# A change to a kernel

A Trainium2 kernel in raw Bass. Each change is traced through the code before it is run; then its result is given, and at the end why.

## The inputs

From the reference program:

~~~python
D_MODEL = 1024
BATCH = 1
SEQ = 1024
DEPTH = 2
DEC_BATCH = 8
DEC_SEQ = 1
PAST_LEN = 1024
PAGE_SIZE = 128
N_MIXERS = 2
N_CONV_LAYERS = (DEPTH + 1) // 2
N_ATTN_LAYERS = DEPTH // 2
CONV_WIDTH = 31
N_HEADS = 16
N_KV_HEADS = 4
HEAD_DIM = D_MODEL // N_HEADS
GROUP = N_HEADS // N_KV_HEADS
ROT_DIM = HEAD_DIM // 4
ROPE_THETA = 500000.0
WINDOW = 128
BLOCK = 128
D_FF = 11 * D_MODEL // 4
FFN_CONV_WIDTH = 3
EPS = 1e-6
kernel_name = "hybrid_conformer_conv_swa_sink_convffn_step"
_drawn_inputs = setup_inputs
def setup_inputs(seed: int = 0) -> dict:
    key = jax.random.key(seed)
    ks = jax.random.split(key, 26)
    def nrm(k, shape, scale=1.0):
        return jax.random.normal(k, shape, jnp.float32) * scale
    buf = min(WINDOW, PAST_LEN)
    qkv_w = (N_HEADS + 2 * N_KV_HEADS) * HEAD_DIM
    return {
        "x_prompt": nrm(ks[0], (BATCH, SEQ, D_MODEL)),
        "x_sample": nrm(ks[1], (DEC_BATCH, DEC_SEQ, D_MODEL)),
        "state_conv": nrm(ks[2], (N_CONV_LAYERS, DEC_BATCH, CONV_WIDTH - 1, D_MODEL), 0.5),
        "cache_k": nrm(ks[3], (N_ATTN_LAYERS, DEC_BATCH, buf, N_KV_HEADS, HEAD_DIM)),
        "cache_v": nrm(ks[4], (N_ATTN_LAYERS, DEC_BATCH, buf, N_KV_HEADS, HEAD_DIM)),
        "state_ffn": nrm(ks[5], (DEPTH, DEC_BATCH, FFN_CONV_WIDTH - 1, D_FF)),
        "norm_mix": 1.0 + nrm(ks[6], (DEPTH, D_MODEL), 0.01),
        "norm_ffn": 1.0 + nrm(ks[7], (DEPTH, D_MODEL), 0.01),
        "norm_final": 1.0 + nrm(ks[8], (D_MODEL,), 0.01),
        "conv_w_pw1": nrm(ks[9], (N_CONV_LAYERS, D_MODEL, 2 * D_MODEL), D_MODEL ** -0.5),
        "conv_b_pw1": nrm(ks[10], (N_CONV_LAYERS, 2 * D_MODEL), 0.01),
        "conv_w_dw": nrm(ks[11], (N_CONV_LAYERS, CONV_WIDTH, D_MODEL), CONV_WIDTH ** -0.5),
        "conv_b_dw": nrm(ks[12], (N_CONV_LAYERS, D_MODEL), 0.01),
        "conv_ln_g": 1.0 + nrm(ks[13], (N_CONV_LAYERS, D_MODEL), 0.01),
        "conv_ln_b": nrm(ks[14], (N_CONV_LAYERS, D_MODEL), 0.01),
        "conv_w_pw2": nrm(ks[15], (N_CONV_LAYERS, D_MODEL, D_MODEL), D_MODEL ** -0.5),
        "conv_b_pw2": nrm(ks[16], (N_CONV_LAYERS, D_MODEL), 0.01),
        "attn_w_qkv": nrm(ks[17], (N_ATTN_LAYERS, D_MODEL, qkv_w), D_MODEL ** -0.5),
        "attn_sinks": nrm(ks[18], (N_ATTN_LAYERS, N_HEADS), 0.5),
        "attn_w_o": nrm(ks[19], (N_ATTN_LAYERS, N_HEADS * HEAD_DIM, D_MODEL), (N_HEADS * HEAD_DIM) ** -0.5),
        "ffn_w_in": nrm(ks[20], (DEPTH, D_MODEL, 2 * D_FF), D_MODEL ** -0.5),
        "ffn_w_dw": nrm(ks[21], (DEPTH, FFN_CONV_WIDTH, D_FF), FFN_CONV_WIDTH ** -0.5),
        "ffn_b_dw": nrm(ks[22], (DEPTH, D_FF), 0.01),
        "ffn_w_down": nrm(ks[23], (DEPTH, D_FF, D_MODEL), D_FF ** -0.5),
    }
def setup_inputs(seed=0):
    import zlib
    import numpy as np
    out = dict(_drawn_inputs(seed))
    spreads = {}
    factors = {'norm_mix': 4.711,
     'norm_ffn': 5.08,
     'norm_final': 34.863,
     'conv_b_pw1': 5.357,
     'conv_b_dw': 4.128,
     'conv_ln_g': 7.02,
     'conv_ln_b': 8.0,
     'conv_b_pw2': 4.699,
     'attn_sinks': 64.0,
     'ffn_b_dw': 8.0}
    for name, (base, spread) in spreads.items():
        noise = np.random.default_rng([zlib.crc32(name.encode()), seed]).standard_normal(out[name].shape)
        drawn = base * np.exp(spread * noise) if base else spread * noise
        out[name] = __import__('jax').numpy.asarray(drawn.astype(out[name].dtype))
    for name, factor in factors.items():
        out[name] = (out[name] * factor).astype(out[name].dtype)
    return out
~~~

## The kernel

This version passes the check below. Parts that the changes do not touch are left out, as marked.

~~~python
from contextlib import ExitStack, contextmanager
import numpy as np
import concourse.bass as bass
from concourse import mybir
F32 = mybir.dt.float32
F32R = mybir.dt.float32r
ALU = mybir.AluOpType
ACT = mybir.ActivationFunctionType
AX = mybir.AxisListType.X
P = 128
D = 1024
KT = D // P
SEQ = 1024
NS = 8
T = SEQ + NS
NCH = 3
CH = T // NCH
BANK = 512
NB = SEQ // P
F = 2816
FT = F // P
# ... lines 22 to 27 left out
HD = 64
GROUP = 4
# ... lines 30 to 32 left out
WIN = 128
EPS = 1e-6
SCALE = HD ** -0.5
# ... lines 36 to 39 left out
R_MIX, R_FFN, R_FIN, R_B1, R_DW, R_BDW, R_LNG, R_LNB, R_B2 = 0, 2, 4, 5, 7, 38, 39, 40, 41
# ... lines 41 to 68 left out
class Count:
    def __init__(self):
        self.n, self.turn = 0, 0
    def up(self):
        self.n += 1
        return 1
    def next(self, by=1):
        self.n += by
        return self.at()
    def at(self, back=0):
        assert self.n - back > 0, "no wait is for less than one signal"
        return self.turn + (self.n - back)
    def due(self, back=0):
        return self.n - back > 0
@contextmanager
def turns(eng, first, last, counts):
    start = {c: c.n for c in counts}
    with eng.Fori(first, last) as i:
        for c, per in counts.items():
            c.turn = (i - first) * per if first else i * per
        yield i
        for c, per in counts.items():
            assert c.n - start[c] == per, (c.n - start[c], per)
    for c, per in counts.items():
        c.turn, c.n = 0, start[c] + per * (last - first)
def build(nc, a):
    ctx = ExitStack()
    with ctx:
        def sb(name, shape, dt=F32, stack=ctx):
            return stack.enter_context(nc.sbuf_tensor(name, shape, dt))
        def sem(name):
            return ctx.enter_context(nc.semaphore(name))
        X = sb("X", [P, KT, T])
        W = sb("W", [P, 2, 2, D], F32R)
        RAW = sb("RAW", [P, 2, D])
# ... lines 104 to 106 left out
        TOK = sb("TOK", [P, 4, NB + 1])
# ... lines 108 to 110 left out
        EPSC = sb("EPSC", [P, 1])
        SMALL = sb("SMALL", [P, 2, 7, GROUP])
# ... lines 113 to 119 left out
        WK = sb("WK", [P, 9, WKP])
        GKEEP = sb("GKEEP", [P, 2, FT, 2 + NS])
# ... lines 122 to 127 left out
        with ExitStack() as s:
            CONV = sb("CONV", [P, KT, T], F32, s)
        with ExitStack() as s:
            MID = sb("MID", [P, 2, 2, T], F32R, s)
        with ExitStack() as s:
            YOUT = sb("YOUT", [P, NB, D], F32, s)
        QA = sb("QA", [P, 2, GROUP, T])
        with ExitStack() as s:
            H = sb("H", [P, 2, KT, T], F32R, s)
# ... lines 137 to 143 left out
        PS = ctx.enter_context(nc.psum_tensor("PS", [P, 8, BANK], F32))
        IDENT, ONES, PERM = (CST[:, c:c + P] for c in (C_ID, C_ONE, C_PERM))
        SEL = CST[:, C_SEL:C_SEL + NS]
        RS, ACC = WK[:, 0, 0:T], WK[:, 1, 0:T]
        SQ = [WK[:, 2, 0:T], WK[:, 3, 0:T]]
# ... lines 149 to 152 left out
        def par(m, r):
            if isinstance(m, int):
                return PAR[:, m, r:r + 1]
            return PAR[:, bass.ds(m, 1), r:r + 1].rearrange("p a b -> p (a b)")
# ... lines 157 to 160 left out
        def tile(t, m, lo=0, hi=T):
            if isinstance(m, int):
                return t[:, m, lo:hi]
            return t[:, bass.ds(m, 1), lo:hi].rearrange("p a b -> p (a b)")
        def htile(part, m):
            if isinstance(m, int):
                return H[:, part, m, :]
            return H[:, part, bass.ds(m, 1), :].rearrange("p a b -> p (a b)")
# ... lines 169 to 171 left out
        s_tab = sem("tables_loaded")
        s_cache = sem("cache_loaded")
# ... lines 174 to 178 left out
        s_tr = sem("transposed")
        s_trr = sem("transpose_taken")
        s_mm = sem("dense_done")
        s_pr = sem("dense_taken")
        s_sq = sem("square_ready")
        s_acc = sem("accumulated")
        s_hh = sem("h_hi_ready")
        s_h = sem("h_ready")
        s_sum = sem("sums_done")
        s_root = sem("roots_ready")
        s_rec = sem("token_scale_ready")
# ... lines 190 to 192 left out
        s_v = sem("dve_own")
# ... lines 194 to 200 left out
        s_gh = sem("glu_hi")
        s_gs = sem("glu_split")
        s_diag = sem("tap_diagonals_ready")
# ... lines 204 to 209 stand in the diff
        s_t2 = sem("last_tap")
        s_gc = sem("gate_conv")
        s_silu = sem("silu_ready")
# ... lines 213 to 215 left out
        s_heads = sem("heads_ready")
        s_kvh = sem("kv_hi")
        s_kv = sem("kv_ready")
# ... lines 219 to 232 left out
        s_small = sem("small_values")
        s_svx = sem("sample_scores_shifted")
        s_sm = sem("sample_mm")
# ... lines 236 to 241 stand in the diff
        w_pw2 = a["conv_w_pw2"][0].rearrange(up, p=P)
        w_qkv = a["attn_w_qkv"][0].rearrange(up, p=P)
        w_in = [a["ffn_w_in"][l].rearrange(up, p=P) for l in range(2)]
        w_dn = [a["ffn_w_down"][l].rearrange("(t p) n -> p t n", p=P) for l in range(2)]
# ... lines 246 to 252 stand in the diff
        STORES = 23
        block = ctx.enter_context(nc.Block())
        @block.sync
        def _(sp):
            ready = Count()
            n = [0]
            def load(src_halves, slot):
                if n[0] >= 2:
                    sp.wait_ge(s_w, ready.at(1))
                n[0] += 1
                for h, src in enumerate(src_halves):
                    dst = RAW[h * HD:(h + 1) * HD, slot, :]
                    dst = dst.rearrange("p (k n) -> p k n", k=src.shape[-2])
                    sp.dma_start(dst, src).then_inc(s_raw[slot], 16)
# ... lines 267 to 292 left out
            with turns(sp, 1, KT, {ready: 2}) as i:
                load(halves(w_pw1, i * P), 0)
                load(halves(w_pw1, i * P + D), 1)
            with turns(sp, 0, KT // 2, {ready: 2}) as i:
# ... lines 297 to 299 left out
            vcol, kcol = (NH + NKV) * HD, NH * HD
            for j, col in enumerate([vcol, vcol + P, kcol, kcol + P]):
                load(halves(w_qkv, col), j % 2)
# ... lines 303 to 308 stand in the diff
                    for b in range(2):
                        dst = RAW[h * HD:(h + 1) * HD, slot, b * BANK:(b + 1) * BANK]
                        sp.dma_start(dst.rearrange("p (g n) -> p g n", g=GROUP),
                                     w_o[h, :, b, :, bass.ds(m * P, P)]).then_inc(s_raw[slot], 8 * 2)
                ready.n += 1
            with turns(sp, 0, KT // 2, {ready: 2}) as i:
                wo(i * 2, 0)
# ... lines 316 to 324 stand in the diff
            sp.wait_ge(s_st, 16 * STORES)
        @block.gpsimd
        def _(pool):
            started, ready, hi = Count(), Count(), Count()
            raw = [Count(), Count()]
            def split(slot, per, free):
# ... lines 331 to 337 left out
                nc.gpsimd.tensor_tensor(W[:, slot, 1, :], RAW[:, slot, :],
                                                  W[:, slot, 0, :].bitcast(F32), ALU.subtract).then_inc(s_w, ready.up())
# ... lines 340 to 347 left out
            def add_conv(i):
# ... lines 349 to 351 left out
                nc.gpsimd.tensor_tensor(ACC, ACC, tile(CONV, i), ALU.add).then_inc(s_cs, 1)
# ... lines 353 to 357 left out
            with turns(pool, 3, KT, {started: 2, ready: 2, hi: 2, raw[0]: 32, raw[1]: 32, tt: 1}) as i:
                split(0, 32, True)
                split(1, 32, True)
                add_conv(i - 2)
# ... lines 362 to 367 stand in the diff
            for u, (n, p, hf) in enumerate(UNITS):
                pool.wait_ge(s_pd, u + 1)
                nc.gpsimd.tensor_tensor(PX[:, hf], PX[:, hf],
                                        SMALL[:, hf, 6, :].unsqueeze(2).broadcast_to((P, GROUP, 2 * P)),
                                        ALU.mult).then_inc(s_pn, 1)
# ... lines 373 to 375 left out
        def attention_dve(dve):
# ... lines 377 to 383 left out
            v.memset(KR[:, :, :, 0:P].bitcast(F32), 0.0).then_inc(s_kv, own.up())
            v.memset(VR[:, :, 0, :].bitcast(F32), 0.0).then_inc(s_kv, own.up())
# ... lines 386 to 451 left out
            def wide(x):
# ... lines 453 to 494 left out
            for p in range(2):
                for hf in range(2):
                    rows, h0 = slice(hf * HD, (hf + 1) * HD), (2 * p + hf) * GROUP
                    src = PS[rows, 1, p * P:(p + 1) * P].rearrange("p (b h) -> p h b", b=NS)[:, h0:h0 + GROUP, :]
# ... lines 499 to 502 left out
        def _(dve):
            own = Count()
            tr, trr = Count(), Count()
            mm, pr = Count(), Count()
            sq, acc = Count(), Count()
            hh, h = Count(), Count()
            sums, root, rec, bc, bcr = (Count() for _ in range(5))
# ... lines 510 to 512 left out
            def split_lo(m, x, gain=None):
                dve.wait_ge(s_hh, hh.next())
                if gain is None:
                    v.tensor_tensor(htile(1, m), x, htile(0, m).bitcast(F32), ALU.subtract).then_inc(s_h, h.up())
                else:
                    v.scalar_tensor_tensor(htile(1, m), x, gain, htile(0, m).bitcast(F32),
                                                 ALU.mult, ALU.subtract).then_inc(s_h, h.up())
            def split_x(row):
                with turns(dve, 0, KT, {hh: 1, h: 1}) as m:
                    split_lo(m, tile(X, m), par(m, row))
            def add_square(o):
                dve.wait_ge(s_sq, sq.next())
                dve.wait_ge(s_acc, acc.at())
                v.tensor_tensor(ACC, ACC, SQ[o], ALU.add).then_inc(s_acc, acc.up())
            def clear_acc():
                if sums.due():
                    dve.wait_ge(s_sum, sums.at())
                v.memset(ACC, 0.0).then_inc(s_acc, acc.up())
            def token_scale():
                dve.wait_ge(s_root, root.next())
                v.reciprocal(TOK[:, 2, :], TOK[:, 1, :]).then_inc(s_rec, rec.up())
            def norm_scale():
# ... lines 535 to 537 left out
                v.tensor_copy(RS[:, 0:SEQ].rearrange("p (c n) -> p c n", c=2), PS[:, 6:8, :]).then_inc(s_bcr, bcr.up())
                dve.wait_ge(s_bc, bc.next())
                v.tensor_copy(RS[:, SEQ:T], PS[:, 6, 0:NS]).then_inc(s_bcr, bcr.up())
                dve.wait_ge(s_bcr, bcr.at())
            def x_add(m, s, bias=None):
                dve.wait_ge(s_mm, mm.next())
                x = chunks(tile(X, m))
                if bias is None:
# ... lines 546 to 551 stand in the diff
            dve.wait_ge(s_tr, tr.next())
            v.tensor_copy(FPAR[:, 0:12, :].rearrange("p m r -> p (m r)"), PS[:, 5, 0:12 * 2 * NFR])
            v.tensor_copy(FPAR[:, 12:FT, :].rearrange("p m r -> p (m r)"), PS[:, 6, 0:10 * 2 * NFR])
            v.tensor_copy(X[:, :, SEQ:T], PS[:, 7, 0:KT * NS].rearrange("p (m n) -> p m n", m=KT))
            v.tensor_scalar(NSINK[:, :], PS[:, 7, 64:64 + NH], -1.0, None, ALU.mult).then_inc(s_acc, acc.up())
            v.tensor_scalar(SINKC[:, 1:2], SINKC[:, 0:1], -1.0, None, ALU.mult)
            v.tensor_copy(PAR[:, :, :].rearrange("p m r -> p (m r)"), PS[:, 0, 0:KT * NPAR]).then_inc(s_trr, trr.up())
            v.tensor_copy(HISTORY.rearrange("p (a n) -> p a n", a=4), PS[:, 1:5, 0:2 * NS * HIST]).then_inc(s_trr, trr.up())
            clear_acc()
            with turns(dve, 0, KT // 2, {tr: 2, trr: 2, sq: 2, acc: 2}) as i:
                for o in range(2):
                    dve.wait_ge(s_tr, tr.next())
                    x = X[:, bass.ds(i * 2 + o, 1), 0:SEQ].rearrange("p a (c n) -> p (a c) n", c=2)
                    v.tensor_copy(x, PS[:, 2 * o:2 * o + 2, :]).then_inc(s_trr, trr.up())
# ... lines 566 to 634 left out
            dve.wait_ge(s_sum, sums.next())
            v.tensor_scalar(chunks(MU), side(0), 1.0 / D, None, ALU.mult).then_inc(s_v, own.up())
            dve.wait_ge(s_v, own.at())
            cen = Count()
            with turns(dve, 0, KT, {cen: 1}) as i:
                c = tile(CONV, i)
# ... lines 641 to 668 stand in the diff
                dve.wait_ge(s_v, own.at())
                def gate(s, f, adds=()):
                    dve.wait_ge(s_mm, mm.next())
                    if t2.due():
                        dve.wait_ge(s_t2, t2.at())
                    v.tensor_tensor(chunks(GB[:, 2:2 + T]), side(s), chunks(RS), ALU.mult).then_inc(s_pr, pr.up())
                    dve.wait_ge(s_t2, t2.next())
                    t = TT[:, 0:SEQ]
                    v.scalar_tensor_tensor(t, GB[:, 1:1 + SEQ], fpar(f, base + FR_W + 1), t, ALU.mult, ALU.add).then_inc(s_v, own.up())
                    if 0 in adds:
                        x_add(0, 1)
                    dve.wait_ge(s_v, own.at())
                    v.scalar_tensor_tensor(t, GB[:, 0:SEQ], fpar(f, base + FR_W), t, ALU.mult, ALU.add).then_inc(s_v, own.up())
                    if 1 in adds:
                        x_add(1, 0)
                    dve.wait_ge(s_v, own.at())
                    t = TT[:, SEQ:T]
                    st = fpar(f, base + FR_ST, 2 * NS).rearrange("p (b j) -> p j b", j=2)
                    v.scalar_tensor_tensor(t, st[:, 1, :], fpar(f, base + FR_W + 1), t, ALU.mult, ALU.add).then_inc(s_v, own.up())
                    dve.wait_ge(s_v, own.at())
                    v.scalar_tensor_tensor(t, st[:, 0, :], fpar(f, base + FR_W), t, ALU.mult, ALU.add).then_inc(s_gc, gc.up())
                def value(s, q):
                    dve.wait_ge(s_silu, silu.next())
                    dve.wait_ge(s_mm, mm.next())
                    if mh.due():
                        dve.wait_ge(s_mh, mh.at())
                    dve.wait_ge(s_v, own.at())
                    v.tensor_tensor(chunks(MM), side(s), chunks(TT), ALU.mult).then_inc(s_pr, pr.up())
                    dve.wait_ge(s_pr, pr.at())
                    v.tensor_tensor(MM, MM, RS, ALU.mult).then_inc(s_m, m_.up())
                    dve.wait_ge(s_mh, mh.next())
                    v.tensor_tensor(MID[:, q, 1, :], MM, MID[:, q, 0, :].bitcast(F32), ALU.subtract).then_inc(s_mid, mid.up())
# ... lines 701 to 704 left out
                with turns(dve, 1, FT // 2, {mm: 12, pr: 12, t2: 2, own: 6, gc: 2, silu: 2, m_: 2, mh: 2, mid: 2}) as i:
                    gate(0, i * 2, adds=(0, 1))
                    for m in range(2, KT):
                        x_add(m, (m + 1) % 2)
# ... lines 709 to 723 stand in the diff
                v.tensor_tensor(chunks(WK[:, 4 + j, 0:T]), side(j), chunks(RS), ALU.mult).then_inc(s_pr, pr.up())
            dve.wait_ge(s_tab, 16)
            v.tensor_tensor(COS, COS, RS, ALU.mult).then_inc(s_v, own.up())
            dve.wait_ge(s_v, own.at())
            v.tensor_tensor(SIN, SIN, RS, ALU.mult).then_inc(s_v, own.up())
            dve.wait_ge(s_v, own.at())
            def raw_heads(s, t):
                dve.wait_ge(s_mm, mm.next())
                if heads.due():
                    dve.wait_ge(s_heads, heads.at())
                v.tensor_copy(chunks(WK[:, 1 + t % 2, 0:T]), side(s)).then_inc(s_pr, pr.up())
            def turn_heads(s, t):
                R = WK[:, 1 + t % 2, 0:T]
                T1 = WK[:, 3, 0:T]
                if heads.due():
                    dve.wait_ge(s_heads, heads.at())
                dve.wait_ge(s_pr, pr.at())
                v.tensor_tensor(T1, R, COS, ALU.mult).then_inc(s_v, own.up())
                dve.wait_ge(s_mm, mm.next())
                dve.wait_ge(s_v, own.at())
                v.tensor_tensor(chunks(R), side(s), chunks(SIN), ALU.mult).then_inc(s_pr, pr.up())
                dve.wait_ge(s_pr, pr.at())
                if t < 2:
                    v.tensor_tensor(WK[:, K_TILE[t], 0:T], T1, R, ALU.add).then_inc(s_heads, heads.up())
# ... lines 748 to 751 left out
                for o in range(2):
                    src = slice(o * HD, (o + 1) * HD)
                    v.tensor_tensor(QA[rows, j // 2, 2 * (q % 2) + o, :], T1[src, :], R[src, :], ALU.add).then_inc(s_heads, heads.up())
# ... lines 755 to 760 left out
            turn_heads(1, KT + 1)
            assert heads.n == HEADS
            attention_dve(dve)
# ... lines 764 to 793 stand in the diff
        @block.scalar
        def _(act):
            sc_ = nc.scalar
            act.dma_start(CST[:, :], a["const_small"]).then_inc(s_const, 16)
            r = lambda k, n=1: WK[k:k + n, 0, 0:D]
            rows = [(r(R_MIX, 2), a["norm_mix"]), (r(R_FFN, 2), a["norm_ffn"]),
                    (r(R_FIN), a["norm_final"].rearrange("(a n) -> a n", a=1)),
                    (r(R_B1, 2), a["conv_b_pw1"].rearrange("a (b n) -> (a b) n", b=2)),
                    (r(R_DW, CW), a["conv_w_dw"][0]), (r(R_BDW), a["conv_b_dw"]), (r(R_LNG), a["conv_ln_g"]),
                    (r(R_LNB), a["conv_ln_b"]), (r(R_B2), a["conv_b_pw2"]),
# ... lines 804 to 820 left out
            act.dma_start(a["new_conv_sample"][0, :, 0:HIST - 1, :], a["state_conv"][0, :, 1:HIST, :]).then_inc(s_st, 16)
            act.dma_start(a["new_ffn_sample"][:, :, 0, :], a["state_ffn"][:, :, 1, :]).then_inc(s_st, 16)
            for new, old in (("new_k_sample", "cache_k"), ("new_v_sample", "cache_v")):
                act.dma_start(a[new][0, :, 0:WIN - 1].rearrange("b w j d -> b (w j d)"),
                              a[old][0, :, 1:WIN].rearrange("b w j d -> b (w j d)")).then_inc(s_st, 16)
            own = Count()
            trr, pr, sq, acc = Count(), Count(), Count(), Count()
            hh, h, sums, root = Count(), Count(), Count(), Count()
            F_ = sc_.activation
            def square(src, dst, reader_back=1):
                act.wait_ge(s_acc, acc.at(reader_back))
                acc.n += 1
                F_(dst, src, ACT.Square).then_inc(s_sq, sq.up())
            def roots():
                act.wait_ge(s_sum, sums.next())
                F_(TOK[:, 1, 0:NB], PS[:, 6, 0:NB], ACT.Sqrt, scale=1.0 / D, bias=EPSC[:, :])
                F_(TOK[0:NS, 1, NB:NB + 1], PS[0:NS, 6, NB:NB + 1], ACT.Sqrt, scale=1.0 / D,
                   bias=EPSC[0:NS, :]).then_inc(s_root, root.up())
# ... lines 839 to 850 stand in the diff
                for o in range(2):
                    act.wait_ge(s_trr, trr.next())
                    square(tile(X, i * 2 + o), SQ[o])
            split_x(R_MIX)
            roots()
            sig, glu, tap0, gh, diag, td = (Count() for _ in range(6))
            def diagonals(i, D_, first):
                for k in range(D_.shape[2]):
                    F_(D_[:, 0, k, :], IDENT, ACT.Identity, scale=par(i, R_DW + CW - NT + first + k))
                    lo = TAPLO[:, bass.ds(i, 1), first + k:first + k + 1].rearrange("p a b -> p (a b)")
# ... lines 861 to 865 left out
            F_(TAPHI, PAR[:, :, R_DW + CW - NT:R_DW + CW], ACT.Copy).then_inc(s_taphi, 1)
            act.wait_ge(s_taplo, 1)
            diagonals(0, DIAGA, 0)
            def conv_act(i):
# ... lines 870 to 872 left out
                F_(GSPLIT[:, 0, 0:WKC], GL[:, 0:WKC], ACT.Copy).then_inc(s_gh, gh.up())
                F_(tile(CKEEP, i, 0, HIST + NS), GL[:, SEQ:WKC], ACT.Copy)
                F_(tile(CONV, i, 0, SEQ), GL[:, 0:SEQ], ACT.Identity, scale=par(i, R_DW), bias=par(i, R_BDW)).then_inc(s_tap0, tap0.up())
# ... lines 876 to 881 left out
            acc.n += 1
            sums.n += 1
            cen, sqd = Count(), Count()
            for m in range(KT):
                act.wait_ge(s_conv, cen.next())
                if m >= 2:
                    act.wait_ge(s_sqd, sqd.next())
                F_(LNSQ[m % 2], tile(CONV, m), ACT.Square).then_inc(s_sq, sq.up())
            act.wait_ge(s_sqd, sqd.next(2))
            F_(chunks(RS), PS[:, 0:3, 0:CH], ACT.Sqrt, scale=1.0 / D, bias=EPSC[:, :]).then_inc(s_root, root.up())
# ... lines 892 to 911 stand in the diff
                    act.wait_ge(s_pr, pr.next())
                    F_(tile(GKEEP[:, l], f, 0, 2 + NS), GB[:, SEQ:2 + T], ACT.Copy)
                    F_(TT, GB[:, 2:2 + T], ACT.Identity, scale=fpar(f, base + FR_W + 2), bias=fpar(f, base + FR_B)).then_inc(s_t2, t2.up())
                    act.wait_ge(s_gc, gc.next())
                    F_(TT, TT, ACT.Silu).then_inc(s_silu, silu.up())
                def value(q):
                    pr.n += 1
                    act.wait_ge(s_m, m_.next())
                    F_(MID[:, q, 0, :], MM, ACT.Copy).then_inc(s_mh, mh.up())
# ... lines 921 to 924 left out
                with turns(act, 1, FT // 2, {pr: 12, t2: 2, gc: 2, silu: 2, m_: 2, mh: 2}) as i:
                    gate(i * 2)
                    pr.n += KT
# ... lines 928 to 956 stand in the diff
                if n > 0:
                    act.wait_ge(s_sc, 4 * (n - 1) + 2 * p + 2)
                F_(QS[:, p, 0, :].rearrange("p (g n) -> p g n", g=GROUP), QA[:, p, :, n * P:(n + 1) * P], ACT.Copy).then_inc(s_qh, qh.up())
            def exps(n, p, hf):
                j = 2 * p + hf
                act.wait_ge(s_nm, nm.next(2))
                for g in range(GROUP):
                    F_(PX[:, hf, g, :], PS[:, 2 * hf + g // 2, (g % 2) * 256:(g % 2 + 1) * 256], ACT.Exp,
                       scale=SCALE, bias=SMALL[:, hf, 1, g:g + 1], accum_out=SMALL[:, hf, 3, g:g + 1])
                F_(SMALL[:, hf, 4, :], SMALL[:, hf, 2, :], ACT.Exp).then_inc(s_ex, ex.up())
# ... lines 967 to 970 left out
            for u, (n, p, hf) in enumerate(UNITS):
                act.wait_ge(s_pt, pt.next())
                F_(PT[:, 0], PS[:, 4:6, :], ACT.Copy).then_inc(s_pth, pth.up())
# ... lines 974 to 979 left out
                F_(QA[rows_, p, :, n * P:(n + 1) * P],
                          PS[rows_, 6 + hf, :].rearrange("p (g n) -> p g n", g=GROUP), ACT.Copy).then_inc(s_ov, ov.up())
            sa = Count()
            act.wait_ge(s_svx, 1)
            ss = WK[0:NH, 7, 0:D + NS]
            F_(WK[0:NH, 6, 400:408], WK[0:NH, 6, 392:400], ACT.Exp, bias=SINKC[:, 0:1])
            F_(ss, ss, ACT.Exp).then_inc(s_sa, sa.up())
            act.wait_ge(s_sv, 5)
            qt = QA[:, :, :, :].rearrange("p a g n -> p (a g) n")
# ... lines 989 to 1003 stand in the diff
                act.dma_start(a["new_ffn_prompt"][l, 0], GROWS[l][0:2, 0:F]).then_inc(s_st, 16)
                act.dma_start(a["new_ffn_sample"][l, :, 1, :], GROWS[l][2:2 + NS, 0:F]).then_inc(s_st, 16)
        def attention_pe(pe, transpose, PASSES):
# ... lines 1007 to 1011 left out
            pe.wait_ge(s_heads, HEADS)
# ... lines 1013 to 1021 left out
            pe.wait_ge(s_kv, kv.next(KV_READY))
# ... lines 1023 to 1104 left out
        def _(pe):
            tr, trr = Count(), Count()
            mm, pr = Count(), Count()
            w, started = Count(), Count()
            h = Count()
            acc = Count()
            sums, rec, bc, bcr = (Count() for _ in range(4))
# ... lines 1112 to 1118 left out
            def dense(side, slot, wait_h=False, hooks={}):
                pe.wait_ge(s_w, w.next())
                begin_group()
                for k in range(KT):
                    if wait_h:
                        pe.wait_ge(s_h, h.next())
                    for q, (wp, hp) in enumerate(PASSES):
                        for c in range(NCH):
                            last = matmul(PS[:, 3 * side + c, 0:CH], W[:, slot, wp, k * P:(k + 1) * P],
                                          H[:, hp, k, c * CH:(c + 1) * CH],
                                          start=(k == 0 and q == 0), stop=(k == KT - 1 and q == 2))
                            if k == 0 and q == 0 and c == 0:
                                last.then_inc(s_wstart, started.up())
                    if k in hooks:
                        hooks[k]()
                last.then_inc(s_mm, mm.up())
# ... lines 1135 to 1149 left out
            def token_sums():
# ... lines 1151 to 1167 left out
            def transpose(out, in_):
                n = in_.shape[0]
                return nc.tensor.transpose(out, in_, IDENT[0:n, 0:n])
# ... lines 1171 to 1183 left out
            last = matmul(PS[:, 7, 64:64 + NH], ONES[0:1, :], WK[0:1, 3, D:D + NH], start=True, stop=True)
            last.then_inc(s_tr, tr.up())
            pe.wait_ge(s_trr, trr.next(2))
            pe.wait_ge(s_x, 16 * NB)
            for m in range(KT):
                o = m % 2
                pe.wait_ge(s_trr, trr.at(1))
                trr.n += 1
                for b in range(NB):
                    last = transpose(PS[:, 2 * o + b // 4, (b % 4) * P:(b % 4 + 1) * P], XIN[:, b, m * P:(m + 1) * P])
# ... lines 1194 to 1200 stand in the diff
                pe.wait_ge(s_diag, diag.next())
                pe.wait_ge(s_gs, gs.next())
                if tt.due():
# ... lines 1204 to 1226 left out
            last.then_inc(s_sum, sums.up())
            sq, sqd = Count(), Count()
            sq.n = KT
            for m in range(KT):
                pe.wait_ge(s_sq, sq.next())
                for c in range(NCH):
                    last = matmul(PS[:, c, 0:CH], ONES, LNSQ[m % 2][:, c * CH:(c + 1) * CH],
                                  start=(m == 0), stop=(m == KT - 1))
                last.then_inc(s_sqd, sqd.up())
            dense(0, 0, wait_h=True)
            dense(1, 1)
            with turns(pe, 1, KT // 2, {w: 2, started: 2, mm: 2, pr: 2}):
# ... lines 1239 to 1245 stand in the diff
                with turns(pe, 1, FT // 2, {w: 6, started: 6, mm: 12, pr: 12, mid: 2}):
                    dense(0, 0)
                    pe.wait_ge(s_mid, mid.next(2))
                    down(1)
                    down(0)
                    dense(1, 1)
                    dense(0, 0)
                    dense(1, 1)
# ... lines 1254 to 1257 left out
            def swap(side, t):
                begin_group()
                raw_group = t + 2 if t < 2 else 2 * t + 1
                pe.wait_ge(s_pr, before + raw_group + 1)
                for c in range(NCH):
                    last = matmul(PS[:, 3 * side + c, 0:CH], PERM, WK[:, 1 + t % 2, c * CH:(c + 1) * CH],
# ... lines 1264 to 1270 stand in the diff
            for t in range(KT):
                swap(0, t)
                dense(1, t % 2)
# ... lines 1274 to 1276 left out
            dense(0, 0, wait_h=True)
            dense(1, 1)
            with turns(pe, 1, KT // 2, {w: 2, started: 2, mm: 2, pr: 2}):
                dense(0, 0)
                dense(1, 1)
            ffn()
            token_sums()
            pe.wait_ge(s_pr, pr.at())
            for m in range(KT):
                last = transpose(PS[0:HIST + NS, m // 4, (m % 4) * P:(m % 4 + 1) * P], CKEEP[:, m, :])
            last.then_inc(s_tr, tr.up())
# ... lines 1288 to 1310 stand in the diff
_INS = ["x_prompt", "x_sample", "state_conv", "cache_k", "cache_v", "state_ffn", "norm_mix", "norm_ffn", "norm_final",
        "conv_w_pw1", "conv_b_pw1", "conv_w_dw", "conv_b_dw", "conv_ln_g", "conv_ln_b", "conv_w_pw2", "conv_b_pw2",
        "attn_w_qkv", "attn_sinks", "attn_w_o", "ffn_w_in", "ffn_w_dw", "ffn_b_dw", "ffn_w_down"]
_OUTS = [("y_prompt", (1, SEQ, D)), ("y_sample", (NS, 1, D)),
         ("new_conv_prompt", (1, 1, HIST, D)), ("new_conv_sample", (1, NS, HIST, D)),
         ("new_k_prompt", (1, 1, WIN, NKV, HD)), ("new_v_prompt", (1, 1, WIN, NKV, HD)),
         ("new_k_sample", (1, NS, WIN, NKV, HD)), ("new_v_sample", (1, NS, WIN, NKV, HD)),
         ("new_ffn_prompt", (2, 1, 2, F)), ("new_ffn_sample", (2, NS, 2, F))]
# ... lines 1319 to 1332 left out
~~~

## The check

Each version is built for the chip and then run in the instruction-level simulator with its race detector on. The run must end, and the outputs must be finite and agree with the reference within bounds. A version can fail by a data race, a semaphore race, a deadlock, NaN or inf, wrong values, a read of memory that it has not written, or a refusal by the build. The simulator fills memory that was never written with NaN and refuses most reads of bytes that still belong to an earlier tile.

## Change 1, to the kernel above

~~~diff
--- before.py
+++ after.py
@@ -204,6 +204,7 @@
         s_td = sem("last_taps_done")
         s_cs = sem("conv_summed")
         s_rs = sem("layer_norm_scale_ready")
+        s_cg = sem("upper_tiles_normed")
         s_tt = sem("last_taps_taken")
         s_conv = sem("conv_done")
         s_g = sem("gate_rows")
@@ -236,6 +237,8 @@
         s_sv = sem("sample_dve")
         s_sa = sem("sample_act")
         s_xg = sem("x_gained")
+        s_ka = sem("gate_rows_taken_by_act")
+        s_ya = sem("odd_y_blocks_taken")
         s_st = sem("stores")
         up = "(k p) n -> p k n"
         w_pw1 = a["conv_w_pw1"][0].rearrange(up, p=P)
@@ -246,7 +249,14 @@
         w_o = a["attn_w_o"][0].rearrange("(a h g d) n -> h d a g n", a=2, h=2, g=GROUP)
         acc_marks = []
         GROWS = [WK[:, 6:9, :].rearrange("p a n -> p (a n)"), WK[:, 0:3, :].rearrange("p a n -> p (a n)")]
+        HALF_F = F // 2
+        def GATE_PS(part):
+            return PS[0:2 + NS, 2 + 3 * part:5 + 3 * part, :].rearrange("p a n -> p (a n)")[:, 0:HALF_F]
+        def Y_PS(b):
+            pair = 2 * (b % 4)
+            return PS[:, pair:pair + 2, :].rearrange("p a n -> p (a n)")
         LNSQ = [WK[:, 2, 0:T], WK[:, 5, 0:T]]
+        LNOUT = LNSQ + [WK[:, 4, 0:T]]
         UNITS = [(n, p, hf) for n in range(NB) for p in range(2) for hf in range(2)]
         HEADS, KV_READY = 2 + 2 * KT, 5
         ROW_DMAS = 20
@@ -303,6 +313,15 @@
             with turns(sp, 0, KT // 2, {ready: 2}) as i:
                 load(halves(w_qkv, i * 2 * P), 0)
                 load(halves(w_qkv, i * 2 * P + P), 1)
+            sp.wait_ge(s_kv, KV_READY)
+            kn, vn = a["new_k_prompt"], a["new_v_prompt"]
+            sp.dma_start(kn[0, 0].rearrange("w j d -> w (j d)"), WK[:, 8, BANK:BANK + 256]).then_inc(s_st, 16)
+            sp.dma_start(vn[0, 0].rearrange("w j d -> w (j d)"), WK[:, 8, BANK + 256:2 * BANK]).then_inc(s_st, 16)
+            for c, new in ((0, "new_v_sample"), (256, "new_k_sample")):
+                sp.dma_start(a[new][0, :, WIN - 1].rearrange("b j d -> b (j d)"), WK[0:NS, 8, c:c + 256]).then_inc(s_st, 16)
+            for c, old in ((0, "cache_k"), (2, "cache_v")):
+                src = a[old][0].rearrange("b (q w) j d -> (b q) (w j d)", q=16)
+                sp.dma_start(WK[:, c:c + 2, 0:D], src.rearrange("p (a n) -> p a n", a=2)).then_inc(s_cache, 16)
             def wo(m, slot):
                 sp.wait_ge(s_w, ready.at(1))
                 for h in range(2):
@@ -316,9 +335,12 @@
                 wo(i * 2 + 1, 1)
             ffn(1)
             yr = Count()
-            yr.n = 2 + KT + 5
+            yr.n = 2 + KT + 3
             for n_ in range(NB):
-                sp.wait_ge(s_trr, yr.next())
+                if n_ % 2 == 0:
+                    sp.wait_ge(s_trr, yr.next())
+                else:
+                    sp.wait_ge(s_ya, n_ // 2 + 1)
                 sp.dma_start(a["y_prompt"][0, n_ * P:(n_ + 1) * P, :], YOUT[:, n_, :]).then_inc(s_st, 16)
             sp.wait_ge(s_trr, yr.next())
             sp.dma_start(a["y_sample"][:, 0, :], WK[0:NS, 4, 0:D]).then_inc(s_st, 16)
@@ -362,6 +384,9 @@
             split(0, 32, True)
             add_conv(KT - 2)
             add_conv(KT - 1)
+            pool.wait_ge(s_rs, 1)
+            for m in range(KT // 2, KT):
+                nc.gpsimd.tensor_tensor(CONV[:, m, :], CONV[:, m, :], RS, ALU.mult).then_inc(s_cg, 1)
             split(1, 32, True)
             stretch(KT - 2 + n_ffn + 4 + KT)
             split(0, 64, True)
@@ -546,6 +571,33 @@
                     v.tensor_tensor(x, side(s), x, ALU.add).then_inc(s_pr, pr.up())
                 else:
                     v.scalar_tensor_tensor(x, side(s), bias, x, ALU.add, ALU.add).then_inc(s_pr, pr.up())
+            def residual(side_of, bias, wide, row):
+                clear_acc()
+                def one(m):
+                    x_add(m, side_of(m % 2), None if bias is None else par(m, bias))
+                with turns(dve, 0, KT // 2 - 1, {mm: 2, pr: 2, sq: 2, acc: 2}) as i:
+                    one2 = [i * 2, i * 2 + 1]
+                    for o in range(2):
+                        x_add(one2[o], side_of(o), None if bias is None else par(one2[o], bias))
+                        if not wide:
+                            add_square(o)
+                    if wide:
+                        add_square(0)
+                        add_square(1)
+                one(KT - 2)
+                if not wide:
+                    add_square(0)
+                one(KT - 1)
+                if row is not None:
+                    for m in range(2):
+                        split_lo(m, X[:, m, :], par(m, row))
+                if wide:
+                    add_square(0)
+                add_square(1)
+                acc_marks.append(acc.n)
+                if row is not None:
+                    with turns(dve, 2, KT, {hh: 1, h: 1}) as m:
+                        split_lo(m, tile(X, m), par(m, row))
             v.memset(EPSC[:, :], EPS)
             v.memset(TOK[:, :, :], 1.0).then_inc(s_v, own.up())
             dve.wait_ge(s_v, own.at())
@@ -641,28 +693,22 @@
                 v.tensor_tensor(c, c, MU, ALU.subtract).then_inc(s_conv, cen.up())
             sq.n += KT
             dve.wait_ge(s_root, root.next())
-            v.reciprocal(RS, RS).then_inc(s_v, own.up())
-            dve.wait_ge(s_v, own.at())
-            y = Count()
-            with turns(dve, 0, KT // 2, {cen: 2, y: 2, hh: 2, h: 2}) as i:
-                for o in range(2):
-                    c = tile(CONV, i * 2 + o)
-                    v.tensor_tensor(c, c, RS, ALU.mult).then_inc(s_conv, cen.up())
-                for o in range(2):
-                    y.n += 1
-                    dve.wait_ge(s_hh, hh.next())
-                    v.tensor_tensor(htile(1, i * 2 + o), LNSQ[o], htile(0, i * 2 + o).bitcast(F32), ALU.subtract).then_inc(s_h, h.up())
-            clear_acc()
-            with turns(dve, 0, KT // 2, {mm: 2, pr: 2, sq: 2, acc: 2}) as i:
-                for o in range(2):
-                    x_add(i * 2 + o, o, par(i * 2 + o, R_B2))
-                    add_square(o)
-            acc_marks.append(acc.n)
+            v.reciprocal(RS, RS).then_inc(s_rs, 1)
+            dve.wait_ge(s_rs, 1)
+            def normed(m):
+                v.tensor_tensor(CONV[:, m, :], CONV[:, m, :], RS, ALU.mult).then_inc(s_conv, cen.up())
+            for m in range(2):
+                normed(m)
+            for m in range(KT):
+                if m + 2 < KT // 2:
+                    normed(m + 2)
+                dve.wait_ge(s_hh, hh.next())
+                v.tensor_tensor(H[:, 1, m, :], LNOUT[m % 3], H[:, 0, m, :].bitcast(F32), ALU.subtract).then_inc(s_h, h.up())
+            residual(lambda o: o, R_B2, False, R_FFN)
             g_, t2, gc, silu, m_, mh, mid = (Count() for _ in range(7))
-            silu.n = y.n
+            silu.n = KT
             GB, TT, MM = WK[:, 4, :], WK[:, 5, 0:T], WK[:, 6, 0:T]
             def ffn(l):
-                split_x(R_FFN + l)
                 norm_scale()
                 base = l * NFR
                 v.memset(GB[:, 0:2], 0.0).then_inc(s_v, own.up())
@@ -709,15 +755,9 @@
                     value(1, 0)
                     gate(0, i * 2 + 1)
                     value(1, 1)
-                clear_acc()
-                with turns(dve, 0, KT // 2, {mm: 2, pr: 2, sq: 2, acc: 2}) as i:
-                    for o in range(2):
-                        x_add(i * 2 + o, (o + 1) % 2)
-                        add_square(o)
-                acc_marks.append(acc.n)
+                residual(lambda o: 1 - o, None, True, R_MIX + 1 if l == 0 else None)
             ffn(0)
             heads = Count()
-            split_x(R_MIX + 1)
             norm_scale()
             for j in range(2):
                 dve.wait_ge(s_mm, mm.next())
@@ -764,30 +804,19 @@
             qt = QA[:, :, :, :].rearrange("p a g n -> p (a g) n")
             with turns(dve, 0, KT, {hh: 1, h: 1}) as m:
                 split_lo(m, tile(qt, m))
-            clear_acc()
-            with turns(dve, 0, KT // 2, {mm: 2, pr: 2, sq: 2, acc: 2}) as i:
-                for o in range(2):
-                    x_add(i * 2 + o, o)
-                    add_square(o)
-            acc_marks.append(acc.n)
+            residual(lambda o: o, None, False, R_FFN + 1)
             ffn(1)
             token_scale()
             dve.wait_ge(s_rec, rec.at())
             dve.wait_ge(s_tr, tr.next())
             v.tensor_copy(WK[0:HIST + NS, 5, 0:D], PS[0:HIST + NS, 0:2, :].rearrange("p a n -> p (a n)")).then_inc(s_trr, trr.up())
             for l in range(2):
-                for part in range(2):
-                    dve.wait_ge(s_tr, tr.next())
-                    n = FT // 2 * P
-                    dst = GROWS[l][0:2 + NS, part * n:(part + 1) * n]
-                    src = PS[0:2 + NS, 2:5, :].rearrange("p a n -> p (a n)")[:, 0:n]
-                    v.tensor_copy(dst, src).then_inc(s_trr, trr.up())
-            with turns(dve, 0, NB // 2, {tr: 2, trr: 2}) as i:
-                for o in range(2):
-                    dve.wait_ge(s_tr, tr.next())
-                    dst = YOUT[:, bass.ds(i * 2 + o, 1), :].rearrange("p a (c n) -> p (a c) n", c=2)
-                    v.tensor_scalar(dst, PS[:, 2 * o:2 * o + 2, :],
-                                            TOK[:, 2, bass.ds(i * 2 + o, 1)], None, ALU.mult).then_inc(s_trr, trr.up())
+                dve.wait_ge(s_tr, tr.next(2))
+                v.tensor_copy(GROWS[l][0:2 + NS, HALF_F:F], GATE_PS(1)).then_inc(s_trr, trr.up())
+            for b in range(0, NB, 2):
+                dve.wait_ge(s_tr, tr.next() if b == 0 else tr.next(2))
+                v.tensor_scalar(YOUT[:, b, :], Y_PS(b), TOK[:, 2, b:b + 1], None, ALU.mult).then_inc(s_trr, trr.up())
+            tr.n += 1
             dve.wait_ge(s_tr, tr.next())
             v.tensor_scalar(WK[0:NS, 4, 0:D], PS[0:NS, 0:2, :].rearrange("p a n -> p (a n)"),
                                     TOK[0:NS, 2, NB:NB + 1], None, ALU.mult).then_inc(s_trr, trr.up())
@@ -839,12 +868,23 @@
             def split_x(row):
                 with turns(act, 0, KT, {hh: 1}) as m:
                     F_(htile(0, m), tile(X, m), ACT.Identity, scale=par(m, row)).then_inc(s_hh, hh.up())
-            def residual_squares():
+            def residual(row):
                 acc.n += 1
-                with turns(act, 0, KT // 2, {pr: 2, acc: 2, sq: 2}) as i:
+                with turns(act, 0, KT // 2 - 1, {pr: 2, acc: 2, sq: 2}) as i:
                     for o in range(2):
                         act.wait_ge(s_pr, pr.next())
                         square(tile(X, i * 2 + o), SQ[o])
+                act.wait_ge(s_pr, pr.next())
+                square(X[:, KT - 2, :], SQ[0])
+                if row is not None:
+                    act.wait_ge(s_mm, pr.n + 1)
+                    for m in range(2):
+                        F_(H[:, 0, m, :], X[:, m, :], ACT.Identity, scale=par(m, row)).then_inc(s_hh, hh.up())
+                act.wait_ge(s_pr, pr.next())
+                square(X[:, KT - 1, :], SQ[1])
+                if row is not None:
+                    with turns(act, 2, KT, {hh: 1}) as m:
+                        F_(htile(0, m), tile(X, m), ACT.Identity, scale=par(m, row)).then_inc(s_hh, hh.up())
             trr.n += 2
             acc.n += 2
             with turns(act, 0, KT // 2, {trr: 2, acc: 2, sq: 2}) as i:
@@ -892,20 +932,22 @@
             act.dma_start(WK[:, 7:9, 0:T], a["const_rope"].rearrange("p (a n) -> p a n", a=2)).then_inc(s_tab, 16)
             y = Count()
             h.n = KT
-            with turns(act, 0, KT // 2, {cen: 2, h: 2, hh: 2, y: 2}) as i:
-                for o in range(2):
+            for m in range(KT):
+                if m < KT // 2:
                     act.wait_ge(s_conv, cen.next())
-                    act.wait_ge(s_h, h.at(1))
-                    h.n += 1
-                    F_(LNSQ[o], tile(CONV, i * 2 + o), ACT.Silu, scale=par(i * 2 + o, R_LNG), bias=par(i * 2 + o, R_LNB)).then_inc(s_silu, y.up())
-                    act.wait_ge(s_silu, y.at())
-                    F_(htile(0, i * 2 + o), LNSQ[o], ACT.Copy).then_inc(s_hh, hh.up())
-            residual_squares()
+                else:
+                    act.wait_ge(s_cg, m - KT // 2 + 1)
+                if m >= 3:
+                    act.wait_ge(s_h, h.next())
+                F_(LNOUT[m % 3], CONV[:, m, :], ACT.Silu, scale=par(m, R_LNG), bias=par(m, R_LNB)).then_inc(s_silu, y.up())
+                act.wait_ge(s_silu, y.at())
+                F_(H[:, 0, m, :], LNOUT[m % 3], ACT.Copy).then_inc(s_hh, hh.up())
+            h.n = 2 * KT
+            residual(R_FFN)
             t2, gc, silu, m_, mh = (Count() for _ in range(5))
             silu.n = y.n
             GB, TT, MM = WK[:, 4, :], WK[:, 5, 0:T], WK[:, 6, 0:T]
             def ffn(l):
-                split_x(R_FFN + l)
                 roots()
                 base = l * NFR
                 def gate(f):
@@ -928,29 +970,21 @@
                     value(0)
                     gate(i * 2 + 1)
                     value(1)
-                residual_squares()
+                residual(R_MIX + 1 if l == 0 else None)
             ffn(0)
-            split_x(R_MIX + 1)
             roots()
-            act.wait_ge(s_heads, HEADS)
-            act.dma_start(WK[:, 7, 0:D], a["const_mask"]).then_inc(s_tab, 16)
             kvh = Count()
+            act.wait_ge(s_mm, pr.n + 4 + 2 * KT)
+            act.wait_ge(s_heads, 2)
             for p in range(2):
                 F_(KR[:, 0, p, P:PADK], WK[:, K_TILE[p], 0:T], ACT.Copy).then_inc(s_kvh, kvh.up())
             F_(IDR[:, :], IDENT, ACT.Copy).then_inc(s_kvh, kvh.up())
+            act.wait_ge(s_heads, HEADS)
+            act.dma_start(WK[:, 7, 0:D], a["const_mask"]).then_inc(s_tab, 16)
             act.wait_ge(s_tab, 32)
             F_(MASK[:, :, :].rearrange("p a n -> p (a n)"), WK[:, 7, 0:D], ACT.Copy).then_inc(s_kvh, kvh.up())
             act.wait_ge(s_kvr, 1)
             F_(VR[:, 0, 1:NB + 1, :].rearrange("p (a b) n -> p a (b n)", b=2), PS[:, 0:4, :], ACT.Copy).then_inc(s_kvh, kvh.up())
-            act.wait_ge(s_kv, KV_READY)
-            kn, vn = a["new_k_prompt"], a["new_v_prompt"]
-            act.dma_start(kn[0, 0].rearrange("w j d -> w (j d)"), WK[:, 8, BANK:BANK + 256]).then_inc(s_st, 16)
-            act.dma_start(vn[0, 0].rearrange("w j d -> w (j d)"), WK[:, 8, BANK + 256:2 * BANK]).then_inc(s_st, 16)
-            for c, new in ((0, "new_v_sample"), (256, "new_k_sample")):
-                act.dma_start(a[new][0, :, WIN - 1].rearrange("b j d -> b (j d)"), WK[0:NS, 8, c:c + 256]).then_inc(s_st, 16)
-            for c, old in ((0, "cache_k"), (2, "cache_v")):
-                src = a[old][0].rearrange("b (q w) j d -> (b q) (w j d)", q=16)
-                act.dma_start(WK[:, c:c + 2, 0:D], src.rearrange("p (a n) -> p a n", a=2)).then_inc(s_cache, 16)
             qh, sc, nm, ex = Count(), Count(), Count(), Count()
             pt, pth, pv, ov = Count(), Count(), Count(), Count()
             def q_hi(n, p):
@@ -989,15 +1023,25 @@
             with turns(act, 0, KT, {hh: 1}) as m:
                 F_(htile(0, m), tile(qt, m), ACT.Copy).then_inc(s_hh, hh.up())
             pr.n += 12 + KT + 2
-            residual_squares()
+            residual(R_FFN + 1)
             ffn(1)
             xg = Count()
             act.wait_ge(s_acc, acc.at())
             for m in range(KT):
                 F_(X[:, m, :], X[:, m, :], ACT.Identity, scale=par(m, R_FIN)).then_inc(s_xg, xg.up())
-            roots()
-            trr.n = 2 + KT
-            act.wait_ge(s_trr, trr.next(5))
+                if m == KT // 2:
+                    roots()
+            BEFORE = 2 + KT
+            ka = Count()
+            for l in range(2):
+                act.wait_ge(s_tr, BEFORE + 2 + 2 * l - 1)
+                F_(GROWS[l][0:2 + NS, 0:HALF_F], GATE_PS(0), ACT.Copy).then_inc(s_ka, ka.up())
+            act.wait_ge(s_rec, sums.n)
+            for b in range(1, NB, 2):
+                act.wait_ge(s_tr, BEFORE + 5 + b + 1)
+                F_(YOUT[:, b, :], Y_PS(b), ACT.Identity, scale=TOK[:, 2, b:b + 1]).then_inc(s_ya, 1)
+            act.wait_ge(s_ka, ka.at())
+            act.wait_ge(s_trr, BEFORE + 3)
             act.dma_start(a["new_conv_prompt"][0, 0], WK[0:HIST, 5, 0:D]).then_inc(s_st, 16)
             act.dma_start(a["new_conv_sample"][0, :, HIST - 1, :], WK[HIST:HIST + NS, 5, 0:D]).then_inc(s_st, 16)
             for l in range(2):
@@ -1194,7 +1238,7 @@
                 last.then_inc(s_tr, tr.up())
             pe.wait_ge(s_trr, trr.at())
             ACCS = iter(acc_marks)
-            dense(0, 0, wait_h=True, hooks={1: token_sums})
+            dense(0, 0, wait_h=True, hooks={2: token_sums})
             dense(1, 1, hooks={1: broadcast, 4: broadcast_samples})
             gs, diag, td, tt = (Count() for _ in range(4))
             def last_taps():
@@ -1239,7 +1283,7 @@
                 dense(0, 0)
                 dense(1, 1)
             def ffn():
-                dense(0, 0, wait_h=True, hooks={1: token_sums})
+                dense(0, 0, wait_h=True, hooks={2: token_sums})
                 dense(1, 1, hooks={1: broadcast, 4: broadcast_samples})
                 dense(0, 0)
                 dense(1, 1)
@@ -1264,7 +1308,7 @@
                                   start=True, stop=True)
                 last.then_inc(s_mm, mm.up())
             before = pr.n
-            dense(0, 0, wait_h=True, hooks={1: token_sums})
+            dense(0, 0, wait_h=True, hooks={2: token_sums})
             dense(1, 1, hooks={1: broadcast, 4: broadcast_samples})
             dense(0, 0)
             dense(1, 1)
@@ -1288,23 +1332,28 @@
             trr.n += 1
             for l in range(2):
                 for part in range(2):
-                    n = FT // 2
-                    pe.wait_ge(s_trr, trr.at())
-                    trr.n += 1
-                    for f in range(n):
-                        last = transpose(PS[0:2 + NS, 2 + f // 4, (f % 4) * P:(f % 4 + 1) * P],
-                                         GKEEP[:, l, part * n + f, :])
+                    if l == 1 and part == 0:
+                        pe.wait_ge(s_ka, 1)
+                    if l == 1 and part == 1:
+                        pe.wait_ge(s_trr, trr.next())
+                    if l == 0 and part == 1:
+                        pe.wait_ge(s_root, sums.n)
+                    for f in range(FT // 2):
+                        last = transpose(GATE_PS(part)[:, f * P:(f + 1) * P], GKEEP[:, l, part * FT // 2 + f, :])
                     last.then_inc(s_tr, tr.up())
+            trr.n += 1
+            pe.wait_ge(s_xg, KT)
+            pe.wait_ge(s_ka, 2)
             pe.wait_ge(s_trr, trr.at())
-            pe.wait_ge(s_xg, KT)
             for b in range(NB):
-                o = b % 2
-                pe.wait_ge(s_trr, trr.at(1))
-                trr.n += 1
+                if b >= 4 and b % 2 == 0:
+                    pe.wait_ge(s_trr, trr.next())
+                elif b >= 4:
+                    pe.wait_ge(s_ya, b // 2 - 1)
                 for m in range(KT):
-                    last = transpose(PS[:, 2 * o + m // 4, (m % 4) * P:(m % 4 + 1) * P], X[:, m, b * P:(b + 1) * P])
+                    last = transpose(Y_PS(b)[:, m * P:(m + 1) * P], X[:, m, b * P:(b + 1) * P])
                 last.then_inc(s_tr, tr.up())
-            pe.wait_ge(s_trr, trr.at(1))
+            pe.wait_ge(s_trr, trr.next())
             for m in range(KT):
                 last = transpose(PS[0:NS, m // 4, (m % 4) * P:(m % 4 + 1) * P], X[:, m, SEQ:T])
             last.then_inc(s_tr, tr.up())
~~~

### Trace

1. The hunks, in order.
 - Three new semaphores: `s_cg`, `s_ka`, `s_ya`.
 - Helpers: `GATE_PS` (banks 2-4 and 5-7), `Y_PS` (bank pairs 0-1 to 6-7), and `LNOUT` (WK rows 2, 5, 4).
 - SP: takes over four K/V stores and the cache loads into WK rows 0-3. The y stores now alternate between `s_trr` and `s_ya`.
 - Pool: normalises CONV tiles 4-7 after `s_rs`.
 - DVE: a `residual` function with early splits of H tiles 0 and 1, a layer norm with three output rows, and a tail that takes half the gate rows and the even y blocks.
 - ACT: the mirror `residual`, layer norm from `s_conv`/`s_cg`, KR copies moved earlier, and a tail with the other gate halves and the odd y blocks.
 - PE: `token_sums` hook moved from k=1 to k=2, and a new tail order.

2. SP stores and cache loads. Is `s_kv` at `KV_READY`=5 enough without ACT's own order? The visible ACT lines before the old position write no part of WK row 8. The DVE signals of `s_kv` come after `turn_heads`, whose T1 and R (rows 3, 1, 2) are consumed by then, and DVE waited `s_mm` for the swaps that read rows 1 and 2. The qkv loads are issued before this wait, so SP does not hold back what `s_kv` needs. No visible conflict.

3. Early KR copies. ACT waits `s_mm` at `pr.n + 4 + 2*KT` = +20, then `s_heads` 2. The PE groups are four dense, then eight of swap plus dense (20 in all), then two swaps, 22 in total, which agrees with `pr.n += 12 + KT + 2`. At 20 every dense reader of H is done. `s_heads` 2 covers both `K_TILE` writes. The `s_kvh` order KR, KR, IDR, MASK, VR is unchanged. The placement of KR and IDR is in left-out lines.

4. Layer norm. Pool multiplies CONV[4..7] after `s_rs`=1, which follows DVE's centring and ACT's squares through `s_root`. ACT at m=4 waits `s_cg` 1, at m=7 waits 4. At m=3, `h.next()` gives KT+1, the split of m=0, freeing `LNOUT[0]`; at m=7 it gives KT+5, the split of m=4, freeing `LNOUT[1]`. DVE signals `cen` KT+1 to KT+4, matching ACT's four waits. Is row 4 still in use, perhaps as MU? ACT writes it at m=2 after DVE's `normed(2)`, which follows all centring. Closed.

5. `residual`. ACT squares tile 6, waits `s_mm` at `pr.n+1` (the dense for tile 7), then writes H[:,0,0..1]; so the last dense reader of H is past. DVE does `one(7)`, whose `x_add` waits the same `s_mm`, then `split_lo`. For the acc chain, with a count `a` before the clear, square 0 waits `a`, square 1 waits a+1 (the clear), and square 7 waits the add of square 5. DVE does that add before `one(6)`, in both wide and narrow forms, so no cycle forms. The hook at k=2 needs `s_h` of tile 2, which DVE splits after the final `add_square`, so `token_sums` is not blocked.

6. Tail, `s_tr` numbering. DVE takes one `s_tr` before the x transposes, then KT, so the base is KT+1. Conv rows give KT+2, gate l0p0 KT+3, l0p1 KT+4, l1p0 KT+5, l1p1 KT+6, y block b KT+7+b, samples KT+15. ACT's gate waits are `BEFORE + 2 + 2*l - 1` = KT+3 and KT+5, exact. Its y waits are `BEFORE + 5 + b + 1` = KT+8+b, one later than needed: b=1 waits for block 2, b=7 waits for the samples. Can that cycle? Block 4 needs DVE's block 0, block 5 needs `s_ya` 1, block 7 needs `s_ya` 2, which comes from block 3 after block 4, and the samples need block 4 taken. No cycle here.

7. Tail, PSUM banks. Gate part 1 of l=0 uses banks 5-7 while ACT's `roots` reads bank 6; PE waits `s_root` at `sums.n`. What are the totals? `s_sum` rises for five token sums (mix 0, ffn 0, mix 1, ffn 1, final) and once for the layer-norm mean: 6. `s_root` rises for five `roots()` and the layer-norm `Sqrt`: 6. The numbers agree.

8. Tail, `act.wait_ge(s_rec, sums.n)`. ACT's `sums.n`: `roots()` after `split_x(R_MIX)` makes 1, the explicit `sums.n += 1` in the layer norm makes 2, ffn(0) 3, the one after ffn(0) 4, ffn(1) 5, and the final one at `m == KT // 2` 6. So ACT waits for `s_rec` >= 6.
 Who raises `s_rec`? The line is `v.reciprocal(TOK[:, 2, :], TOK[:, 1, :]).then_inc(s_rec, rec.up())`, in `token_scale`, once per call. It runs for the norms of mix 0, ffn 0, mix 1 and ffn 1, and once at the end: 5.
 Does the layer norm add one? Its reciprocal is `v.reciprocal(RS, RS).then_inc(s_rs, 1)`, a different semaphore. `s_root` has that sixth increment and `s_rec` does not.
 Could a left-out line add it? Lines 535-537 and 566-634 are not printed, but the role of `s_rec` is the token scale, and its visible producer is that single line. On the printed count the semaphore stops at 5.

9. Consequence. ACT stops before its odd y blocks, so `s_ya` stays 0. PE at b=5 waits `s_ya` 1 (`b // 2 - 1` = 1) and stops. SP at n_=1 waits `s_ya` 1 and stops. ACT's later row stores are not issued either, so `s_st` never reaches 16*23. No other engine can raise `s_rec`: DVE has made its last `token_scale` call.

10. Weighing. The reordered residuals, layer norm, moved DMAs and bank sharing close on the printed waits. The `s_rec` threshold of 6 against five producers is met on every schedule, and it blocks ACT, then PE and SP. The only uncertainty is a sixth increment in the left-out DVE lines. The forecast is a hang in the tail.

Verdict before the run: it deadlocks (chance of passing: 10 in 100).

### Result

The version deadlocked.

~~~text
DeadlockException: Deadlock detected!
simulate(): machine quiescent with 42 timeline(s) still parked — deadlock:
  core 0 I-2708: parked on SemWait { wait: SyncWait { sync_type: semaphore, id: 111, ant_name: Some("transposed"), wait_mode: sem_ge_imm, wait_value: Some(21), wait_reg: None }, receive_overhead_ns: 7 }
  core 0 I-3946: parked on SemWait { wait: SyncWait { sync_type: semaphore, id: 121, ant_name: Some("token_scale_ready"), wait_mode: sem_ge_imm, wait_value: Some(6), wait_reg: None }, receive_overhead_ns: 4 }
  core 0 I-474: parked on SemWait { wait: SyncWait { sync_type: semaphore, id: 173, ant_name: Some("odd_y_blocks_taken"), wait_mode: sem_ge_imm, wait_value: Some(1), wait_reg: None }, receive_overhead_ns: 0 }
  core 0 I-9711: parked on SemWait { wait: SyncWait { sync_type: semaphore, id: 173, ant_name: Some("odd_y_blocks_taken"), wait_mode: sem_ge_imm, wait_value: Some(1), wait_reg: None }, receive_overhead_ns: 29 }
[cut]
~~~

## Trying a fix

Steps 8 and 9 found this fault: "token_scale_ready" is `s_rec`, parked at 6, and both "odd_y_blocks_taken" waits and "transposed" 21 follow from it. The repair must leave the layer norm out of the threshold, giving 5; raising `s_rec` there would signal no token scale.

~~~diff
--- before.py
+++ after.py
@@ -1037,5 +1037,5 @@
                 act.wait_ge(s_tr, BEFORE + 2 + 2 * l - 1)
                 F_(GROWS[l][0:2 + NS, 0:HALF_F], GATE_PS(0), ACT.Copy).then_inc(s_ka, ka.up())
-            act.wait_ge(s_rec, sums.n)
+            act.wait_ge(s_rec, sums.n - 1)
             for b in range(1, NB, 2):
                 act.wait_ge(s_tr, BEFORE + 5 + b + 1)
~~~

The wait becomes 5, which the final `token_scale` supplies before ACT reads `TOK[:, 2]`. The odd block waits of 17, 19, 21 and 23 on `s_tr` are late by one but reachable, since the samples transpose needs only DVE's block 4. `s_ya` then reaches 4, and `s_trr` ends at 18 for SP. The remaining risk is a race or a wrong value in the tail that the hang hid; the printed bank and row waits close. Chance of passing: 86 in 100.

The patched version passed the check.

The run confirms that a threshold of 5 lets the tail end with right outputs; the patched version was not run on a chip. The patch cures the fault and gives up no part of the change. "The samples transpose needs only DVE's block 4" is false: PE also issues blocks 5 to 7 first, behind `s_ya` 1 and 2. The late `BEFORE + 5 + b + 1` remains: ACT's block b needlessly waits for PE's next transposes.

## Why change 1 failed

The deciding rule comes from the code: a threshold must not exceed the increments that its semaphore gets. Before the change DVE alone scaled the y blocks, behind `dve.wait_ge(s_rec, rec.at())`, and `rec` rises with `s_rec` itself, so the layer norm could not enter the count. A chip would hang too, since the instructions themselves never raise the semaphore a sixth time; not run.

The trace in hindsight. The forecast was right, by the right cause. Step 8 decided it, and step 9 gave the chain that the message shows, save DVE's wait for `s_tr` 21: that is block 6, which PE does not reach while it stands at block 5. One side statement is false. Step 2: "The visible ACT lines before the old position write no part of WK row 8"; in fact ACT issues `act.dma_start(WK[:, 7:9, 0:T], a["const_rope"]...)`, which fills rows 7 and 8. It is ordered by DVE's `dve.wait_ge(s_tab, 16)`, so nothing follows from it. Step 8 rested on left-out lines for the absence of a sixth increment; the wait parked at 6, and the pass of the patched version at 5, settle that. Step 3 left the KR and IDR placement to unseen lines, and step 4 that of MU; the simulator pass raises no objection there, and a chip is not run.

To carry over. When a new wait on one semaphore takes its threshold from a counter kept for another, count the increments of both from the start of the program up to the event that the wait is for, including a stage such as the layer norm that raises only one of them.
